# A change to a kernel

A Trainium2 kernel in Tile for eight cores. Each change is traced through the code before it is run; then its result is given, and at the end why.

## The inputs

From the reference program:

~~~python
D_MODEL = 2048
BATCH = 1
SEQ = 256
DEPTH = 1
GRID_W = 64
CTX_LEN = 256
MIX_WIDTH = D_MODEL
RWKV_WIDTH = D_MODEL // 2
RWKV_HEAD = 64
RWKV_HEADS = RWKV_WIDTH // RWKV_HEAD
W_LORA = 64
A_LORA = 64
G_LORA = 128
GMLP_WIDTH = MIX_WIDTH - RWKV_WIDTH
GMLP_GROUPS = 16
GMLP_GROUP = GMLP_WIDTH // GMLP_GROUPS
CHUNK = 128
D_FF = 5632
N_MOD = 9
RWKV_IN = 3 * RWKV_WIDTH + W_LORA + A_LORA + G_LORA
IN_WIDTH = RWKV_IN + 2 * GMLP_WIDTH
RWKV_SPLITS = (RWKV_WIDTH, 2 * RWKV_WIDTH, 3 * RWKV_WIDTH,
               3 * RWKV_WIDTH + W_LORA, 3 * RWKV_WIDTH + W_LORA + A_LORA)
ALPHA = (2.0 * DEPTH) ** 0.25
BETA = (8.0 * DEPTH) ** -0.25
LN_EPS = 1e-5
GN_EPS = 64e-5
kernel_name = "hymba_rwkv7_gmlp_macaron_deepnorm_dit"
_first_inputs = setup_float32
_narrow_inputs = setup_float32
~~~

The reference program's inputs, by name, type and shape, before any split over the cores:

~~~text
x: bfloat16 [1, 256, 2048]
c: bfloat16 [1, 2048]
ctx: bfloat16 [1, 256, 2048]
c_ctx: bfloat16 [2048]
w_ada: bfloat16 [1, 2048, 18432]
b_ada: bfloat16 [1, 18432]
ln_g: bfloat16 [1, 3, 2048]
ln_b: bfloat16 [1, 3, 2048]
ffn_a_wi: bfloat16 [1, 2048, 11264]
ffn_a_wo: bfloat16 [1, 5632, 2048]
ffn_b_wi: bfloat16 [1, 2048, 11264]
ffn_b_wo: bfloat16 [1, 5632, 2048]
w_in: bfloat16 [1, 2048, 5376]
mu_shift: bfloat16 [1, 3328]
w0: bfloat16 [1, 2, 1024]
w_up: bfloat16 [1, 2, 64, 1024]
a0: bfloat16 [1, 2, 1024]
a_up: bfloat16 [1, 2, 64, 1024]
g_up: bfloat16 [1, 128, 1024]
k_k: bfloat16 [1, 1024]
k_a: bfloat16 [1, 1024]
r_k: bfloat16 [1, 16, 64]
gn_g: bfloat16 [1, 1024]
gn_b: bfloat16 [1, 1024]
gm_ln_g: bfloat16 [1, 1024]
gm_ln_b: bfloat16 [1, 1024]
gm_ws: bfloat16 [1, 16, 128, 128]
gm_bs: bfloat16 [1, 16, 128]
w_out: bfloat16 [1, 2048, 2048]
~~~

## The kernel

This version passes the check below. Parts that the changes do not touch are left out, as marked.

~~~python
import ml_dtypes
import numpy as np
import concourse.bass as bass
from concourse import mybir
OP = mybir.AluOpType
AF = mybir.ActivationFunctionType
BF = mybir.dt.bfloat16
F32 = mybir.dt.float32
RG = [list(range(8))]
ALPHA = 2.0 ** 0.25
LN_EPS = 1e-5
GN_EPS = 64e-5
LOGW = -0.5 * float(np.exp(-0.5))
GELU_C = 0.7978845608028654
# ... lines 15 to 20 stand in the diff
    p = np.arange(128)
    ident = np.eye(128)
# ... lines 23 to 31 left out
        same = (a[:, None] >> (s + 1)) == (j[None, :] >> (s + 1))
# ... lines 33 to 45 left out
def kernel(tc, ins, outs):
    nc = tc.nc
    V, S, G, PE = nc.vector, nc.scalar, nc.gpsimd, nc.tensor
# ... lines 49 to 55 stand in the diff
            kw = {}
            if tag:
                kw["tag"] = tag
            if bufs:
                kw["bufs"] = bufs
            return pool.tile(shape, dt, name=name, **kw)
        cnt = [0]
        def ps(tag, bufs, shape=(128, 512), dt=F32):
            cnt[0] += 1
            return pp.tile(list(shape), dt, name=f"ps{cnt[0]}", tag=tag, bufs=bufs)
        def pf():
            return ps("ffn", 2)
# ... lines 68 to 72 left out
        def mm(out, lhsT, rhs, start, stop):
            PE.matmul(out, lhsT, rhs, start=start, stop=stop, skip_group_check=True)
        def tt(eng, out, a, b, op):
            eng.tensor_tensor(out, a, b, op=op)
        def after(a, b):
            tc.add_manual_dep(a.ins, b.ins.name, SYNC, reason="order")
# ... lines 79 to 84 left out
        def xchg2(outs_, in_, compute, **kw):
            with tc.collective(replica_groups=RG, shared_outs=outs_, sems=2) as cc:
                incs = []
                for half in range(2):
                    yield from compute(half)
# ... lines 90 to 92 left out
        def run(g, label=None):
            for x in g:
                if label is not None and x == label:
                    return
        def until(g, label):
            for x in g:
                if x == label:
                    return
                yield
        def chain(*gs):
            for g in gs:
                yield from g
        def both(a, b):
            live = [a, b]
            while live:
                for g in list(live):
                    if next(g, live) is live:
                        live.remove(g)
                    else:
                        yield
        def warm(n):
            pq = pf()
            for _ in range(n):
                mm(pq[:], ident, mks[:].rearrange("p m d j -> p (m d j)")[:, 0:512], True, True)
        def weave(main, filler, every=1, label=None):
            n = 0
            for x in main:
                if label is not None and x == label:
                    return
# ... lines 122 to 127 stand in the diff
            i = nc.sync.dma_start(out=out, in_=in_)
            if len(recent) >= depth[0]:
                after(i, recent[-depth[0]])
            recent.append(i)
            return i
# ... lines 133 to 137 left out
        S.dma_start(out=cst[:], in_=cdram[:, :])
# ... lines 139 to 145 left out
        S.dma_start(out=cT[:, 0, :], in_=ins["c"][0].rearrange("(p k) -> p k", k=16))
        S.dma_start(out=cT[:, 1, :], in_=ins["c_ctx"].rearrange("(p k) -> p k", k=16))
        wada_v = ins["w_ada"][0].rearrange("(p k) n -> p k n", k=16)
        wada = {}
        def load_wada(j):
            ts_ = []
            for kh in range(2):
                if j < 5:
                    t = st(f"wada{j}{kh}", [128, 8, 256], tag="wada", bufs=4)
                else:
                    t = st(f"wada{j}{kh}", [128, 8, 256], tag=f"w{'gu'[j % 2]}{(j - 5) // 2}{kh}")
                ld(t[:], wada_v[:, kh * 8:kh * 8 + 8, bass.ds(psp * 256 + j * 2048, 256)])
                ts_.append(t)
            wada[j] = ts_
        xin = {}
        def load_x(s):
            xin[s] = st(f"in_{s}", [128, 2, D], tag="in", bufs=2)
            for b in range(2):
                ld(xin[s][:, b], ins[s][0][b * 128:b * 128 + 128, :])
        bada = st("bada", [18, 128])
        bview = ins["b_ada"][0].rearrange("(j n) -> j n", j=9)
        for i in range(2):
            S.dma_start(out=bada[i * 9:i * 9 + 9, :], in_=bview[:, bass.ds(pact * 256 + i * 128, 128)])
# ... lines 169 to 171 left out
        def load_wi(nm, grps):
            wi = ins[f"ffn_{nm}_wi"][0].rearrange("(k p) n -> p k n", p=128)
            w = {}
            for grp in grps:
                for kh in range(2):
                    ks = slice(kh * 8, kh * 8 + 8)
                    if grp < 2:
                        for q, off in (("g", 0), ("u", 5632)):
                            w[q, grp, kh] = st(f"w{q}{nm}{grp}{kh}", [128, 8, 256], tag=f"w{q}{grp}{kh}")
                            ld(w[q, grp, kh][:], wi[:, ks, bass.ds(psp * FF + off + grp * 256, 256)])
                    else:
                        t = st(f"wt{nm}{kh}", [128, 8, 384], tag=f"wt{kh}")
                        ld(t[:, :, 0:192], wi[:, ks, bass.ds(psp * FF + 512, 192)])
                        ld(t[:, :, 192:256], wi[:, ks, bass.ds(psp * FF + 5632 + 640, 64)])
                        ld(t[:, :, 256:384], wi[:, ks, bass.ds(psp * FF + 5632 + 512, 128)])
                        w["t", kh] = t
            return w
        wo5 = st("wo5", [128, D])
# ... lines 190 to 192 left out
        def load_wo(nm):
            wo = ins[f"ffn_{nm}_wo"][0]
            o = []
            for kt in range(6):
                t = st(f"wo{nm}{kt}", [128, D], tag=f"wo{kt}") if kt < 5 else wo5
                n = 128 if kt < 5 else 64
                ld(t[0:n, :], wo[bass.ds(psp * FF + kt * 128, n), :])
                o.append(t)
            return o
        wA = load_wi("a", (0,))
        winv = ins["w_in"][0].rearrange("(k p) n -> p k n", p=128)
        win = {}
        def load_win(nm):
            off = {"wag": 3072, "k": 1024, "v": 2048, "r": 0, "u": 3328, "v2": 4352}[nm]
            if nm == "wag":
                win[nm] = st("win_wag", [128, 16, 256], tag="in", bufs=2)
                for kh in range(2):
                    ks = slice(kh * 8, kh * 8 + 8)
                    ld(win[nm][:, ks], winv[:, ks, off:off + 256])
            elif nm in ("u", "v2"):
                if "uv" not in win:
                    win["uv"] = st("win_uv", [128, 16, 256], tag="in", bufs=2)
                o = 0 if nm == "u" else 128
                win[nm] = win["uv"][:, :, o:o + 128]
                for kh in range(2):
                    ks = slice(kh * 8, kh * 8 + 8)
                    ld(win[nm][:, ks], winv[:, ks, bass.ds(psp * 128 + off, 128)])
            else:
                win[nm] = st(f"win_{nm}", [128, 16, 128], tag="wada", bufs=4)
                for kh in range(2):
                    ks = slice(kh * 8, kh * 8 + 8)
                    ld(win[nm][:, ks], winv[:, ks, bass.ds(psp * 128 + off, 128)])
# ... lines 225 to 228 left out
        G.memset(onesb[:], 1.0 / D)
# ... lines 230 to 232 left out
        PE.transpose(bT_ps[:], bada[:], ident[0:18, 0:18])
# ... lines 234 to 238 left out
        def params():
            prT_ps = ps("s1", 4, (128, 160), BF)
            PE.transpose(prT_ps[:, 0:64], prm[:], ident[0:64, 0:64])
            PE.transpose(prT_ps[:, 64:160], lnp[:], ident[0:96, 0:96])
# ... lines 243 to 265 left out
        mu3 = ins["mu_shift"][0][0:3072].rearrange("(m n) -> m n", m=3)
        prow(30, mu3[:, bass.ds(pact * 128, 128)])
        prow(33, ins["mu_shift"][0][3072:3328].rearrange("(m n) -> m n", m=2))
        prow(35, ins["w0"][0][:, bass.ds(pact * 128, 128)])
        prow(37, ins["a0"][0][:, bass.ds(pact * 128, 128)])
        for r, nm in ((39, "k_k"), (40, "k_a"), (42, "gn_g"), (43, "gn_b"), (18, "gm_ln_g"), (19, "gm_ln_b")):
            prow(r, ins[nm][0:1, bass.ds(pact * 128, 128)])
        prow(41, ins["r_k"].rearrange("a h n -> a (h n)")[:, bass.ds(pact * 128, 128)])
        lnp = st("lnp", [96, 128])
        for n, nm in enumerate(("ln_g", "ln_b")):
            S.dma_start(out=lnp[n * 48:n * 48 + 48, :], in_=ins[nm][0].rearrange("l (k p) -> (l k) p", p=128))
        modF = st("modF", [128, 9, 2, 16], F32)
        def do_mods(js, behind=None):
            for al in mods_of(js, behind):
                pass
            spread(js, al)
        def mods_of(js, behind=None):
            n = len(js)
            own = st(f"mo{js[0]}", [128, n, 2, 2], F32)
            for jj, j in enumerate(js):
                pm = pd()
                for i in range(2):
# ... lines 288 to 299 stand in the diff
        def spread(js, al):
            for jj, j in enumerate(js):
                for i in range(2):
                    V.tensor_copy(modF[:, j].rearrange("p s (r i) -> p s r i", i=2)[:, :, :, i],
                                  al[:, :, jj, i, :].rearrange("p r s -> p s r"))
        xT = {}
        xres = {}
        def do_transposes(s):
            xT[s] = st(f"xT_{s}", [128, 16, T], tag=f"h_{s}")
            for k in range(0, 16, 2):
                pt = ps("s1", 4, (128, 2, T), BF)
                for kk in range(2):
                    for b in range(2):
                        PE.transpose(pt[:, kk, b * 128:b * 128 + 128], xin[s][:, b, (k + kk) * 128:(k + kk + 1) * 128], ident)
# ... lines 314 to 317 left out
            xres[s] = st(f"xres_{s}", [128, 16, 32], tag=f"xres_{s}")
            V.tensor_copy(xres[s][:], xT[s][:, :, bass.ds(pdve * 32, 32)])
# ... lines 320 to 325 left out
        def silu_mul(nm, f, pq, n):
            a = st(f"act_{nm}{f}", [128, T], tag=f"act{f}", bufs=2 if f < 2 else 1) if n == 128 else act5
            th = st(f"th_{nm}{f}", [128, T], F32, tag="th", bufs=2)
            up = pq[:, 256:512] if n == 128 else pq[64:128, 0:256]
            S.activation(th[0:n], pq[0:n, 0:256], AF.Tanh, scale=0.5)
            V.scalar_tensor_tensor(th[0:n], th[0:n], 1.0, pq[0:n, 0:256], op0=OP.add, op1=OP.mult)
# ... lines 332 to 349 left out
        def up_last(w, h, nm, acts):
            pq = pf()
            for half in range(2):
                for k in range(16):
                    mm(r3(pq[:, half * 256:half * 256 + 256]), w["t", k // 8][:, k % 8, half * 256:half * 256 + 128], h(k), k == 0, k == 15)
                    if k % 4 == 3:
                        yield
            acts.append(silu_mul(nm, 4, pq, 128))
            pq = pf()
            for k in range(16):
                mm(r3(pq[:, 0:256]), w["t", k // 8][:, k % 8, 128:256], h(k), k == 0, k == 15)
                if k % 4 == 3:
                    yield
            acts.append(silu_mul(nm, 5, pq, 64))
            yield
        def up(w, h, nm, acts):
            yield from up_pair(w, h, nm, 0, acts)
            yield from up_pair(w, h, nm, 1, acts)
            yield from up_last(w, h, nm, acts)
        def down(o, acts, gate, nm, hs, got):
            part = st(f"part_{nm}", [128, 2, 8, 8, 32], tag=f"h_{hs}")
            got += [st(f"got_{nm}{half}", [128, 8, 8, 32], tag=f"got{half}") for half in range(2)]
            def compute(half):
                for d2 in range(4):
                    pq = pd() if d2 % 2 else pf()
                    for q in range(2):
                        dt_ = half * 8 + d2 * 2 + q
                        n = len(acts)
                        for kt in range(n):
                            mm(pq[:, q * 256:q * 256 + 256], o[kt][:, dt_ * 128:dt_ * 128 + 128], acts[kt], kt == 0, kt == n - 1)
                    for q in range(2):
                        dt_ = half * 8 + d2 * 2 + q
                        dst = part[:, half, :, d2 * 2 + q, :]
                        src = r3(pq[:, q * 256:q * 256 + 256])
                        if q == 0:
                            S.activation(dst, src, AF.Copy, scale=gate[:, dt_:dt_ + 1])
                        else:
                            V.tensor_scalar_mul(dst, src, gate[:, dt_:dt_ + 1])
                    yield
            yield from xchg2([g[:] for g in got], lambda half: part[:, half], compute, rearrange="R p S d t -> S p R d t")
# ... lines 390 to 399 left out
        def rsqrt(out, x, t, bits):
            V.tensor_scalar(out.bitcast(I32), x.bitcast(I32), -0.5, float(0x5F3759DF), op0=OP.mult, op1=OP.add)
            for _ in range(bits):
# ... lines 403 to 405 left out
        def lnorm(got, res, nm, out):
            y = st(f"y_{nm}", [128, 16, 32], F32, tag="k_RHS_" if nm == "ac" else "m_lw")
            yb = st(f"yb_{nm}", [128, 16, 2, 32], tag="k_WZ_" if nm == "ac" else "m_ex")
            stp = p1()
            for half in range(2):
                hs = slice(half * 8, half * 8 + 8)
# ... lines 412 to 419 stand in the diff
                warm(2)
            for k in range(16):
                mm(stp[:, 0:64], onesb[:], yb[:, k].rearrange("p a t -> p (a t)"), k == 0, k == 15)
            if nm == "wo":
# ... lines 424 to 441 stand in the diff
            ab = st(f"ab_{nm}", [128, 2, 16], F32)
            tt(V, ab[:, 0], lng(l), modF[:, 3 * m + 1, si, :], OP.mult)
# ... lines 444 to 446 left out
        def ln_next(got, res, nm0, ab, hs_, nm, out):
            own = st(f"ho_{nm}", [128, 16, 32], tag="ho")
            tm = None if nm == "1c" else st(f"tm_{nm}", [128, 16, 32], F32, tag="m_cf")
            h = st(f"h_{nm}", [128, 2, 8, 8, 32], tag=f"h_{hs_}")
            zs = []
            ln = lnorm(got, res, nm0, zs)
            def compute(half):
                for _ in ln:
                    yield
                    if len(zs) > half:
# ... lines 457 to 463 stand in the diff
            out["z"] = zs
            out["h"] = lambda k: h[:, k // 8, :, k % 8, :]
            yield
        def residual(z, l, nm):
            res = st(f"res_{nm}", [128, 16, 32], F32, tag="resx")
            for half in range(2):
                hs = slice(half * 8, half * 8 + 8)
                tt(G, res[:, hs], z[half], bt_(lng(l)[:, hs], 8), OP.mult)
            tt(G, res[:], res[:], bt_(lnb(l)), OP.add)
            return res
        diag = {}
        SEP = ("wa", "k")
        def make_diag(nm, row, kinds):
            n_ = len(kinds) + 1
            t = st(f"dg_{nm}_{n_}", [128, n_, 128]) if n_ == 3 and nm in SEP else st(f"dg_{nm}_{n_}", [128, 5, 128], tag=f"dg_{nm}")
            om = st(f"om_{nm}_{len(kinds)}", [128, len(kinds) + 1], F32)
# ... lines 480 to 485 left out
        rows = {"r": 30, "k": 31, "v": 32, "wa": 33, "g": 34}
        diags = {}
        def diags_x():
            for nm in ("wa", "k", "v", "r", "g"):
                diags[nm, "x"] = make_diag(nm, rows[nm], (0, 1, 2, 3))
        def diags_ctx():
            for nm in ("wa", "k", "v"):
                diags[nm, "ctx"] = make_diag(nm, rows[nm], (4, 5))
# ... lines 494 to 498 left out
        depth[0] = 3
        wA.update(load_wi("a", (1,)))
        load_x("ctx")
        wA.update(load_wi("a", (2,)))
        load_wada(2)
        woA = load_wo("a")
        load_wada(3)
        load_wada(4)
        ax, ac, gotx, gotc = [], [], [], []
        upx, upc = up(wA, hx0, "ax", ax), None
        run(upx, "pair")
        do_transposes("ctx")
        run(upx, "pair")
        hc0 = modulate0("ctx")
        run(upx)
        do_mods((2,))
        upc = up(wA, hc0, "ac", ac)
        run(upc, "pair")
        run(down(woA, ax, gates(0, 0, 0.25, "ax"), "ax", "x", gotx))
        do_mods((3, 4), last_gate[0])
        depth[0] = 2
        mks = st("mks", [128, 9, 2, 64])
        ld(mks[:].rearrange("p m d j -> p (m d j)"), mdram[:, :])
# ... lines 522 to 528 left out
        ld(wup[0:64], ins["w_up"][0].rearrange("d l n -> l d n")[:, :, bass.ds(psp * 128, 128)])
        ld(aup[64:128], ins["a_up"][0].rearrange("d l n -> l d n")[:, :, bass.ds(psp * 128, 128)])
        ld(gup[:], ins["g_up"][0][:, bass.ds(psp * 128, 128)])
        for nm in ("wag", "k", "v", "r", "u", "v2"):
            load_win(nm)
        depth[0] = 1
# ... lines 535 to 537 left out
        ld(wsn[:], ins["gm_ws"][0].rearrange("g p q -> p g q")[:, bass.ds(psp * 2, 2), :])
        bs2 = st("bs2", [2, 128])
        ld(bs2[:], ins["gm_bs"][0][bass.ds(psp * 2, 2), :])
        ab1x = affine_coef(0, 0, "1x", 1)
        ab1c = affine_coef(0, 1, "1c", 1)
        for _ in range(3):
            next(upc)
        LX = {}
        with tc.high_priority():
            run(ln_next(gotx, xres["x"], "ax", ab1x, "x", "1x", LX))
        run(upc)
        run(upc)
        h1x = LX["h"]
        def proj(h, nm):
            pq = pd()
            w = win["wag" if nm in ("wa", "g") else nm]
# ... lines 554 to 560 stand in the diff
            pad = pads[("wa", "k", "v", "r", "g").index(nm)]
            if s == "x":
                S.copy(pad[:, 1:5, 1:65], pq[:, 0:256].rearrange("p (r c) -> p r c", c=64))
                return [pad[:, 1:5, 1:65], pad[:, 1:5, 0:64], pad[:, 1:5, 2:66], pad[:, 0:4, 1:65], pad[:, 2:6, 1:65]]
            pad = pad[:].rearrange("p r c -> p (r c)")[:, 0:258]
            G.memset(pad[:, 0:258:257], 0.0)
            S.copy(pad[:, 1:257], pq[:, 0:256])
            return [pad[:, 1:257], pad[:, 0:256], pad[:, 2:258]]
        def shift(views, nm, s):
            o = pd() if nm in ("k", "v") else p1() if s == "ctx" else pf()
            dg = diags[nm, s]
            for n, v in enumerate(views):
                dst = o[:, 0:256].rearrange("p (r c) -> p r c", c=64) if s == "x" else o[:, 0:256]
                mm(dst, dg[:, n, :], v, n == 0, n == len(views) - 1)
# ... lines 575 to 584 left out
        for nm_, n_ in sizes:
            a_ = next(k for k in range(5) if free[k] >= n_)
# ... lines 587 to 589 left out
        def room(a):
            if a not in rooms:
                rooms[a] = st(f"room{a}", [128, D], tag=f"wo{a}")
            return rooms[a]
        def prep(h, s, R):
            isx = s == "x"
            wk = lambda nm, shape, dt=F32: st(f"{nm}_{s}", shape, dt, tag=f"m_{nm}")
            def keep(nm, shape, dt=BF):
# ... lines 598 to 602 left out
                    return v if len(ax) == 1 else v.rearrange(f"p ({' '.join(ax)}) -> p {' '.join(ax)}", **dict(zip(ax, shape[1:])))
                return st(f"{nm}_{s}", shape, dt, tag=f"k_{nm}_{s if nm in ('GT', 'H', 'eL') else ''}")[:]
# ... lines 605 to 623 stand in the diff
            for d in range(2):
                mm(zw[:, d * 256:d * 256 + 256], wup[:, d, :], twa[:], True, True)
            for d in range(2):
                mm(za[:, d * 256:d * 256 + 256], aup[:, d, :], twa[:], True, True)
# ... lines 628 to 647 stand in the diff
            eL = keep("eL", [128, 2, 4], F32)
            R["eL"] = eL
# ... lines 650 to 681 stand in the diff
                for d in range(2):
# ... lines 683 to 698 stand in the diff
            Ktt = keep("Ktt", [128, 2, 2, 128])
# ... lines 700 to 725 stand in the diff
            def bonus():
# ... lines 727 to 736 stand in the diff
                for hh in range(2):
# ... lines 738 to 754 left out
            v1 = lambda t: t.rearrange("p d h b j -> p (d h b j)")
# ... lines 756 to 793 stand in the diff
            cps = [(cp, slice(cp * 64, cp * 64 + 64)) for cp in range(2)]
# ... lines 795 to 800 left out
            more = rest()
# ... lines 802 to 810 left out
            for s_ in range(1, 6):
                m1s = []
                for d in range(2):
# ... lines 814 to 824 stand in the diff
                    for cp, c in cps:
                        mm(xq[c, 0:256], i64[c], f1(Qd[d][c]), True, False)
                    quad(xq, 0, M1, Qd[d], False)
                    if s_ < 5:
# ... lines 829 to 842 stand in the diff
            WZ = keep("WZ", [128, 8, 128])
            for half in range(2):
                wp = p1()
                for u4 in range(4):
# ... lines 847 to 853 stand in the diff
            for cp, c in cps:
                gp_ = p1()
                for u in range(8):
                    d, b = u // 4, u % 2
                    db, hs = d * 2 + b, hsl(u)
# ... lines 859 to 869 stand in the diff
                PT = Rt[:].rearrange("p d (b c t) -> p d b c t", c=2, t=64)
                YB = keep("YB", [128, 2, 2, 64], F32)
                for cp, c in cps:
# ... lines 873 to 876 left out
                    for hh in range(2):
                        hs = slice(hh * 64, hh * 64 + 64)
                        for b in range(2):
                            o = bk_[hs, 256 + b * 64:256 + b * 64 + 64]
                            for d in range(2):
                                u = d * 4 + hh * 2 + b
# ... lines 883 to 891 stand in the diff
        def gm_proj():
            qs = []
            gx = st("gx", [128, 2, T], F32, tag="m_ic")
            for nm in ("v2", "u"):
# ... lines 896 to 915 stand in the diff
            gcp = p1()
# ... lines 917 to 932 stand in the diff
            for g_ in range(2):
# ... lines 934 to 939 stand in the diff
            mm(mxp[:, 0:256].rearrange("p (b q) -> p b q", b=2), sel2, bs2[:].unsqueeze(1).broadcast_to([2, 2, 128]), True, False)
            for b in range(2):
# ... lines 942 to 948 stand in the diff
        gp = gm_proj()
        mods = []
        wout = {}
        def late_mods():
            for js in ((5,), (6, 7, 8)):
# ... lines 954 to 1007 stand in the diff
            if M.get(d) is None:
                V.tensor_copy(new[:], R["H"][:, cp, d, b, :])
            else:
                sp_ = p1()
# ... lines 1012 to 1030 stand in the diff
            for hh in range(2):
                hs = slice(hh * 64, hh * 64 + 64)
                for d in range(2):
                    mm(yp[hs, ch * 64:ch * 64 + 64], M0[d, ch][hs, :], Rx["PT"][hs, d, b, cp, :], d == 0, d == 1)
        yy = st("yy", [128, T], F32, tag="m_kk")
        tt(V, yy[:], yp[:, 0:256], Rx["YB"][:].rearrange("p b c t -> p (b c t)"), OP.add)
# ... lines 1037 to 1046 left out
        tt(V, yy[:], yy[:], Rx["g"][:], OP.mult)
        tt(V, yy[:], yy[:], gr[:], OP.mult)
        mix0 = st("mix0", [128, T])
        tt(V, mix0[:], yy[:], Rx["c2"][:], OP.add)
        goto, L2 = [], {}
        ab2 = affine_coef(1, 0, "2x", 2)
        run(down([wout[1], wout[0]], [mix1[:], mix0[:]], gates(1, 0, 1.0, "wo"), "wo", "x", goto))
        run(ln_next(goto, x1, "wo", ab2, "x", "2x", L2))
        h2 = L2["h"]
        ab, gotb, z3 = [], [], []
        run(up(wB, h2, "bx", ab))
        x2 = residual(L2["z"], 1, "2x")
        run(down(woB, ab, gates(2, 0, 0.25, "bx"), "bx", "x", gotb))
        run(lnorm(gotb, x2, "bx", z3))
# ... lines 1061 to 1067 left out
        for q in range(4):
            for i in range(4):
                PE.transpose(pt[q * 32:q * 32 + 32, i, :], ob[:, q * 4 + i, :], ident)
        fin = st("fin", [128, 512], tag="k_Ap_")
        V.tensor_copy(fin[:], pt[:].rearrange("p i c -> p (i c)"))
        fall = st("fall", [128, 8, 512], tag="in", bufs=2)
# ... lines 1074 to 1077 left out
~~~

## The check

Each version is built for the chip and then run in the instruction-level simulator with its race detector on. The run must end, and the outputs must be finite and agree with the reference within bounds. A version can fail by a data race, a semaphore race, a deadlock, NaN or inf, wrong values, a read of memory that it has not written, or a refusal by the build. The simulator fills memory that was never written with NaN and refuses most reads of bytes that still belong to an earlier tile. Tile gives a tile its slot at its first write; tiles of one tag take their slots in the order in which the code first writes them, while other ready work may be reordered; a deadlock over slots is found when the kernel is built. The race detector takes semaphore waits and drains, with what follows from them, as order. Queue order serves between TensorE's matmuls and transposes, except in the row-tile case below; on another engine it does not order a compute instruction's write after an earlier compute instruction's read, whatever the distance. It also counts as data races, when nothing orders them, two engines on one PSUM bank and 32-partition quadrant, reads included; two matmuls from different row tiles of one tiling mode into one bank and quadrant; and two Pool instructions in which different Q7 cores both read or both write the same 16 partitions, the cores being counted from each operand's start partition. A wait on an engine's compute instruction covers its earlier compute instructions. Most reads of SBUF or PSUM bytes last written under another tensor's name are refused, padding included.

## Change 1, to the kernel above

~~~diff
--- before.py
+++ after.py
@@ -15,6 +15,7 @@
 D = 2048
 FF = 704
 T = 256
+ORDER = ""
 def input_shard_spec():
     return {}
 def _consts():
@@ -49,7 +50,7 @@
     psp = nc.sync.partition_id()
     pact = nc.scalar.partition_id()
     pdve = nc.vector.partition_id()
-    FIXED = {mybir.EngineType.PE}
+    FIXED = {mybir.EngineType.PE, mybir.EngineType.DVE, mybir.EngineType.Activation}
     SYNC = mybir.DependencyInfo(mybir.DependencyClass.Sync, mybir.DependencyReason.DATA)
     with tc.sbuf_pool(name="sb", bufs=1) as pool, tc.psum_pool(name="ps", bufs=1) as pp:
         def st(name, shape, dt=BF, tag=None, bufs=None):
@@ -122,6 +123,11 @@
                 n += 1
                 if n % every == 0:
                     next(filler, None)
+        def order(streams):
+            for ch in ORDER:
+                next(streams[int(ch)], None)
+            for g in streams:
+                run(g)
         recent = []
         depth = [2]
         def ld(out, in_):
@@ -288,12 +294,14 @@
                     for k in range(16):
                         mm(pm[:, i * 2:i * 2 + 2], wada[j][k // 8][:, k % 8, i * 128:i * 128 + 128], csb[:, :, k], k == 0, k == 15)
                     yield
+                yield
                 bj = bT[:].rearrange("p (i j) -> p i j", j=9)[:, :, j:j + 1]
                 i_ = V.tensor_tensor(own[:, jj], pm[:, 0:4].rearrange("p (i s) -> p i s", s=2), bj.broadcast_to([128, 2, 2]), op=OP.add)
                 if behind is not None:
                     after(i_, behind)
                 if j % 3 == 1:
                     V.tensor_scalar_add(own[:, jj], own[:, jj], 1.0)
+                yield
             al = st(f"ma{js[0]}", [128, 8, n, 2, 2], F32)
             xchg(al[:], own[:], stream="mods", repeat="R p j i s -> S p R j i s")
             yield al
@@ -412,8 +420,11 @@
                 pq = p1()
                 for r in range(8):
                     mm(pq[:, 0:256], ident, got[half][:, r].rearrange("p d t -> p (d t)"), r == 0, r == 7)
+                yield
                 tt(V, y[:, hs], r3(pq[:, 0:256]), res[:, hs], OP.add)
+                yield
                 S.activation(yb[:, hs, 1, :], y[:, hs], AF.Square)
+                yield
                 V.tensor_copy(yb[:, hs, 0, :], y[:, hs])
                 yield
             if nm == "wo":
@@ -424,18 +435,26 @@
                 warm(14)
             yield
             sm = st(f"sm_{nm}", [128, 4, 32], F32, tag="sm")
+            yield
             V.tensor_copy(sm[:, 0], stp[:, 0:32])
+            yield
             tt(V, sm[:, 2], sm[:, 0], sm[:, 0], OP.mult)
+            yield
             V.scalar_tensor_tensor(sm[:, 1], stp[:, 32:64], LN_EPS / ALPHA ** 2, sm[:, 2], op0=OP.add, op1=OP.subtract)
+            yield
             rsqrt(sm[:, 3], sm[:, 1], sm[:, 2], 2)
             for half in range(2):
                 hs = slice(half * 8, half * 8 + 8)
+                yield
                 tt(V, y[:, hs], y[:, hs], bm_(sm[:, 0], 8), OP.subtract)
+                yield
                 if half == 1:
                     yield
             for half in range(2):
                 hs = slice(half * 8, half * 8 + 8)
+                yield
                 tt(V, y[:, hs], y[:, hs], bm_(sm[:, 3], 8), OP.mult)
+                yield
                 out.append(y[:, hs])
                 yield
         def affine_coef(l, si, nm, m):
@@ -457,7 +476,9 @@
                         break
                 hs = slice(half * 8, half * 8 + 8)
                 t = zs[half] if tm is None else tm[:, hs]
+                yield
                 tt(V, t, zs[half], bt_(ab[:, 0, hs], 8), OP.mult)
+                yield
                 tt(V, own[:, hs], t, bt_(ab[:, 1, hs], 8), OP.add)
                 yield
             yield from xchg2([h[:, 0], h[:, 1]], lambda half: own[:, half * 8:half * 8 + 8], compute, repeat="R p d t -> S p R d t")
@@ -554,7 +575,7 @@
             off = 128 if nm == "g" else 0
             for k in range(16):
                 mm(r3(pq[:, 0:256]), w[:, k, off:off + 128], h(k), k == 0, k == 15)
-                if k == 7:
+                if k % 4 == 3:
                     yield
             return pq
         def pad_of(pq, nm, s):
@@ -605,19 +626,29 @@
             p1 = (lambda dt=F32, n=512: ps("ffn", 2, (128, n), dt)) if isx else p1_
             views = {}
             for nm in ("wa", "k", "v", "r", "g") if isx else ("wa", "k", "v"):
-                views[nm] = pad_of((yield from proj(h, nm)), nm, s)
+                pq = yield from proj(h, nm)
+                views[nm] = pad_of(pq, nm, s)
                 yield nm
             wa = shift(views["wa"], "wa", s)
             twa = wk("twa", [128, T], BF)
+            yield
             S.activation(twa[0:64], wa[0:64], AF.Tanh)
+            yield
             S.copy(twa[64:128], wa[64:128])
+            yield
             k_ps = shift(views["k"], "k", s)
             sq = wk("sq", [128, T], BF)
+            yield
             S.activation(sq[:], k_ps, AF.Square, scale=col(39))
+            yield
             kk = wk("kk", [128, T])
+            yield
             V.tensor_scalar_mul(kk[:], k_ps, col(39))
+            yield
             xk = wk("xk", [128, T], BF)
+            yield
             S.copy(xk[:], k_ps)
+            yield
             yield "S"
             zw = p1()
             za = p1()
@@ -628,20 +659,32 @@
             lw = wk("lw", [128, 2, T])
             ic = wk("ic", [128, 2, T])
             for d in range(2):
+                yield
                 S.activation(lw[:, d, :], zw[:, d * 256:d * 256 + 256], AF.Tanh, bias=hb[:, d:d + 1], scale=0.5)
+                yield
             for d in range(2):
+                yield
                 S.activation(ic[:, d, :], za[:, d * 256:d * 256 + 256], AF.Tanh, bias=hb[:, 2 + d:3 + d], scale=0.5)
+                yield
+            yield
             V.tensor_scalar(fl(lw[:]), fl(lw[:]), 1.0, LOGW, op0=OP.add, op1=OP.mult)
+            yield
             v_ps = shift(views["v"], "v", s)
             xv = st(f"xv_{s}", [128, T], tag="k_xv", bufs=2)
+            yield
             S.copy(xv[:], v_ps)
+            yield
             yield "Z"
             ss = p1()
             mm(ss[:, 0:256], block, sq[:], True, True)
             nr = wk("nr", [128, T])
+            yield
             V.tensor_scalar_max(nr[:], ss[:, 0:256], 1e-24)
+            yield
             S.activation(nr[:], nr[:], AF.Ln)
+            yield
             S.activation(nr[:], nr[:], AF.Exp, scale=-0.5)
+            yield
             cf = wk("cf", [128, 2, T])
             ex = wk("ex", [128, 2, T])
             sm1 = smask[:].rearrange("p a b -> p (a b)")
@@ -650,32 +693,53 @@
             en = wk("en", [128, 2, T], BF)
             Ap = keep("Ap", [128, 2, T])
             exb = Ap
+            yield
             V.tensor_tensor_scan(cf[:, 0, :], sm1, lw[:, 0, :], 0.0, OP.mult, OP.add)
+            yield
             tt(V, ex[:, 0, :], cf[:, 0, :], lw[:, 0, :], OP.subtract)
+            yield
             S.activation(en[:, 0, :], cf[:, 0, :], AF.Exp, scale=-1.0)
+            yield
             S.activation(exb[:, 0, :], ex[:, 0, :], AF.Exp)
+            yield
             V.tensor_tensor_scan(cf[:, 1, :], sm1, lw[:, 1, :], 0.0, OP.mult, OP.add)
+            yield
             S.activation(eL[:], cf[:].rearrange("p d (c l) -> p d c l", l=64)[:, :, :, 63], AF.Exp)
+            yield
             c1 = cf[:, 1, :].rearrange("p (c l) -> p c l", l=64)
+            yield
             tt(V, ex[:, 1, :].rearrange("p (c l) -> p c l", l=64), c1[:, :, 63:64].broadcast_to([128, 4, 64]), c1, OP.subtract)
+            yield
             tt(V, cf[:, 1, :], ex[:, 1, :], lw[:, 1, :], OP.add)
+            yield
             S.activation(exb[:, 1, :], ex[:, 1, :], AF.Exp)
+            yield
             S.activation(en[:, 1, :], cf[:, 1, :], AF.Exp, scale=-1.0)
+            yield
             yield "A"
             Bn = keep("Bn", [128, 2, T])
             icn = Bn
             kdf = wk("kdf", [128, 2, T], BF)
             kkb = wk("kkb", [128, T], BF)
+            yield
             tt(V, kkb[:], kk[:], nr[:], OP.mult)
+            yield
             V.tensor_scalar(fl(icn[:]), fl(ic[:]), -0.5, -0.5, op0=OP.mult, op1=OP.add)
+            yield
             tt(V, icn[:], bc2(kkb[:]), icn[:], OP.mult)
+            yield
             tt(V, Ap[:], bc2(kkb[:]), exb[:], OP.mult)
+            yield
             tt(V, fl(Bn[:]), fl(icn[:]), fl(en[:]), OP.mult)
             yield
             G.tensor_scalar(fl(kdf[:]), fl(ic[:]), kac[:, 0:1], kac[:, 1:2], op0=OP.mult, op1=OP.add)
+            yield
             tt(G, kdf[:], kdf[:], bc2(xk[:]), OP.mult)
+            yield
             Kt = keep("Kt", [128, 2, T])
+            yield
             tt(V, fl(Kt[:]), fl(kdf[:]), fl(en[:]), OP.mult)
+            yield
             yield "B"
             def transposed():
                 pt = ps("s1", 4, (128, 4, 128), BF)
@@ -683,16 +747,21 @@
                     for b in range(2):
                         PE.transpose(pt[:, d * 2 + b, :], Ap[:, d, b * 128:b * 128 + 128], ident)
                 for hh in range(2):
+                    yield
                     S.copy(RHS[:, :, hh, :, 64:128], pt[:, :, hh * 64:hh * 64 + 64].rearrange("p (d b) k -> p d b k", d=2))
-                yield
+                    yield
+                yield "step"
                 pt = ps("s1", 4, (128, 8, 128), BF)
                 for d in range(2):
                     for b in range(2):
                         PE.transpose(pt[:, d * 2 + b, :], Bn[:, d, b * 128:b * 128 + 128], ident)
                         PE.transpose(pt[:, 4 + d * 2 + b, :], Kt[:, d, b * 128:b * 128 + 128], ident)
+                yield
                 S.copy(Bt[:].rearrange("p d b k -> p (d b) k"), pt[:, 0:4, :])
+                yield
                 S.copy(Ktt[:].rearrange("p d b k -> p (d b) k"), pt[:, 4:8, :])
                 yield
+                yield "step"
             RHS = keep("RHS", [128, 2, 2, 2, 128])
             Vt = keep("Vt", [128, 2, 128])
             Bt = keep("Bt", [128, 2, 2, 128])
@@ -700,26 +769,41 @@
             if isx:
                 r_ps = shift(views["r"], "r", s)
                 xr = wk("xr", [128, T], BF)
+                yield
                 S.copy(xr[:], r_ps)
+                yield
                 Rt = keep("Rt", [128, 2, T])
                 ei = Rt
+                yield
                 S.activation(fl(ei[:]), fl(cf[:]), AF.Exp)
+                yield
                 g_ps = shift(views["g"], "g", s)
                 sg = wk("sg", [128, T])
+                yield
                 S.activation(sg[:], g_ps, AF.Tanh, scale=0.5)
+                yield
                 sgb = st("sgb", [128, T], tag="m_twa")
+                yield
                 V.tensor_scalar(sgb[:], sg[:], 0.5, 0.5, op0=OP.mult, op1=OP.add)
+                yield
                 tt(V, Rt[:], bc2(xr[:]), ei[:], OP.mult)
                 yield
                 gp = pd()
                 mm(gp[:, 0:256], gup[:], sgb[:], True, True)
                 R["g"] = keep("gg", [128, T])
+                yield
                 S.copy(R["g"][:], gp[:, 0:256])
+                yield
                 rb = st("rb", [128, T], F32, tag="m_sg")
+                yield
                 tt(G, rb[:], kdf[:, 0, :], kdf[:, 1, :], OP.add)
+                yield
                 rbb = wk("rbb", [128, T], BF)
+                yield
                 V.tensor_scalar_mul(xr[:], xr[:], col(41))
+                yield
                 tt(G, rbb[:], rb[:], xr[:], OP.mult)
+                yield
                 yield "C"
             else:
                 yield "C"
@@ -727,10 +811,15 @@
                 bp = p1()
                 mm(bp[:, 0:256], block, rbb[:], True, True)
                 c2 = keep("c2", [128, T])
+                yield
                 tt(V, c2[:], bp[:, 0:256], xv[:], OP.mult)
+                yield
                 V.tensor_scalar_add(c2[:], c2[:], col(43))
+                yield
                 tt(V, c2[:], c2[:], R["g"][:], OP.mult)
+                yield
                 V.tensor_scalar_mul(R["g"][:], R["g"][:], col(42))
+                yield
                 R["c2"] = c2
             def prods(types):
                 banks = []
@@ -756,38 +845,56 @@
             q4 = lambda ap: ap.rearrange("p (d b j) -> p d b j", d=2, b=2)
             bk = prods([(Ap, Bn), (Bn, Ap)])
             for hh in range(2):
+                yield
                 tt(V, NT[:, :, hh], q4(bk[hh][:, 256:512]), mask(0, 2), OP.mult)
+                yield
                 tt(V, X[:, :, hh], q4(bk[hh][:, 0:256]), mask(2, 2), OP.mult)
+                yield
+            yield
             tt(V, v8(X[:]), v8(X[:]), i64b, OP.add)
+            yield
             for hh in range(2):
+                yield
                 tt(V, Q[:, :, hh], q4(bk[hh][:, 256:512]), mask(8, 2), OP.mult)
+                yield
+            yield
             tt(V, v8(Q[:]), v8(Q[:]), i64b, OP.add)
+            yield
             yield "D"
             def rest():
                 bk = prods([(Kt, Ap), (Bn, Rt)] if isx else [(Kt, Ap)])
                 for hh in range(2):
+                    yield
                     tt(V, LkT[:, :, hh], q4(bk[hh][:, 0:256]), mask(0, 2), OP.mult)
+                    yield
                     if isx:
+                        yield
                         tt(V, ArbT[:, :, hh], q4(bk[hh][:, 256:512]), mask(1, 2), OP.mult)
-                yield
+                        yield
+                yield "step"
                 yield from transposed()
                 pt = ps("s1", 4, (128, 2, 128))
                 for b in range(2):
                     mm(pt[:, b, :], xv[:, b * 128:b * 128 + 128], center, True, True)
+                yield
                 S.copy(Vt[:], pt[:])
                 yield
+                yield "step"
                 if isx:
                     bk = prods([(Kt, Rt)])
                     for hh in range(2):
+                        yield
                         tt(V, ArkT[:, :, hh], q4(bk[hh][:, 0:256]), mask(1, 2), OP.mult)
-                    yield
+                        yield
+                    yield "step"
                 lv_ps = p1()
                 each(lv_ps, u8(LkT), lambda u: Vt[:, u % 2, hsl(u)])
+                yield
                 S.copy(RHS[:].rearrange("p d h b k -> p (d h b) k")[:, :, 0:64], lv_ps[:].rearrange("p (u k) -> p u k", k=64))
                 yield
+                yield "step"
                 if isx:
-                    bonus()
-                    yield
+                    yield from bonus()
             if isx:
                 ArbT = keep("ArbT", [128, 2, 2, 2, 64])
                 ArkT = keep("ArkT", [128, 2, 2, 2, 64])
@@ -814,11 +921,12 @@
                     m1p = p1()
                     quad(m1p, 0, NT[:, d], Xd[d], True)
                     M1 = keep(f"M1{d}", [128, 2, 2, 64])
+                    yield
                     tt(V, f2(M1[:]), m1p[:, 0:256].rearrange("p (u j) -> p u j", j=64),
                        mks[:, 2 + s_, d:d + 1, :].broadcast_to([128, 4, 64]), OP.mult)
+                    yield
                     m1s.append(M1)
-                next(more, None)
-                yield
+                yield from until(more, "step")
                 for d in range(2):
                     M1 = m1s[d][:]
                     xq = p1()
@@ -829,14 +937,18 @@
                         Qn = keep(f"Q{d}{s_ % 2}", [128, 2, 2, 64])
                         quad(xq, 256, Qd[d], M1, True)
                         Xn = keep(f"X{d}{s_ % 2}", [128, 2, 2, 64])
+                        yield
                         tt(V, f1(Xn), xq[:, 256:512], f1(Xd[d]), OP.add)
+                        yield
                         Xd[d] = Xn
                     else:
                         Qn = QT[:, d]
+                    yield
                     S.copy(f1(Qn), xq[:, 0:256])
+                    yield
                     Qd[d] = Qn
                 yield
-            run(more)
+            yield from more
             Q = QT
             yield "E"
             RH = RHS[:].rearrange("p d h b k -> p (d h b) k")
@@ -847,7 +959,9 @@
                     u = half * 4 + u4
                     for cp, c in cps:
                         mm(wp[c, u4 * 128:u4 * 128 + 128], u8(Q)(u)[c], RH[c, u, :], True, True)
+                yield
                 (V.tensor_copy if half else S.copy)(WZ[:, half * 4:half * 4 + 4, :].rearrange("p u k -> p (u k)"), wp[:])
+                yield
             yield
             GT = keep("GT", [128, 2, 4, 64])
             H = keep("H", [128, 2, 2, 2, 64])
@@ -859,11 +973,15 @@
                     mm(gp_[hs, db * 64:db * 64 + 64], WZ[c, u, 64:128], Bt[c, d, b, hs], True, True)
                     mm(gp_[hs, 256 + db * 64:256 + db * 64 + 64], Bt[c, d, b, hs], WZ[c, u, 0:64], True, False)
                     mm(gp_[hs, 256 + db * 64:256 + db * 64 + 64], Ktt[c, d, b, hs], Vt[c, b, hs], False, True)
+                yield
                 tt(V, GT[:, cp], gp_[:, 0:256].rearrange("p (u k) -> p u k", k=64), i64.unsqueeze(1).broadcast_to([128, 4, 64]), OP.add)
+                yield
                 ev = eL[:].rearrange("p d (b c) -> p d b c", c=2)[:, :, :, cp:cp + 1]
                 for d in range(2):
+                    yield
                     tt(V, H[:, cp, d], gp_[:, 256 + d * 128:256 + d * 128 + 128].rearrange("p (u k) -> p u k", k=64),
                        ev[:, d].broadcast_to([128, 2, 64]), OP.mult)
+                    yield
             R["GT"], R["H"] = GT, H
             yield "F"
             if isx:
@@ -883,9 +1001,13 @@
                                 mm(o, WZ[c, u, 0:64], u8(ArbT)(u)[c], d == 0, False)
                                 mm(o, Vt[c, b, hs], u8(ArkT)(u)[c], False, d == 1)
                     for d in range(2):
+                        yield
                         tt(V, PT[:, d, :, cp, :], bk_[:, d * 128:d * 128 + 128].rearrange("p (b t) -> p b t", t=64),
                            Rt[:, d, :].rearrange("p (b c t) -> p b c t", c=2, t=64)[:, :, cp, :], OP.add)
+                        yield
+                    yield
                     V.tensor_copy(YB[:, :, cp, :], bk_[:, 256:384].rearrange("p (b t) -> p b t", t=64))
+                    yield
                 R["PT"], R["YB"] = PT, YB
             yield
         gel = {}
@@ -896,20 +1018,32 @@
                 pq = pd()
                 for k in range(16):
                     mm(r3(pq[:, 0:256]), win[nm][:, k, :], h1x(k), k == 0, k == 15)
+                    if k % 4 == 3:
+                        yield
                 n = 0 if nm == "v2" else 1
+                yield
                 S.copy(gx[:, n], pq[:, 0:256])
+                yield
                 q = st(f"gq_{nm}", [128, T], F32, tag="th", bufs=2)
+                yield
                 S.activation(q[:], pq[:, 0:256], AF.Square)
+                yield
                 qs.append((nm, n, q))
                 yield nm
             for nm, n, q in qs:
+                yield
                 V.tensor_scalar(q[:], q[:], 0.044715, 1.0, op0=OP.mult, op1=OP.add)
+                yield
                 tt(V, q[:], q[:], gx[:, n], OP.mult)
+                yield
                 S.activation(q[:], q[:], AF.Tanh, scale=GELU_C)
+                yield
             yield
             for nm, n, q in qs:
                 gel[nm] = st(f"go_{nm}", [128, T])
+                yield
                 V.scalar_tensor_tensor(gel[nm][:], q[:], 1.0, gx[:, n], op0=OP.add, op1=OP.mult)
+                yield
             yield
         mix1 = st("mix1", [128, T])
         def gm_mix():
@@ -917,16 +1051,23 @@
             mm(gcp[:, 0:256], center, gel["v2"][:], True, True)
             yield
             gsq = st("gsq", [128, T], tag="m_sq")
+            yield
             S.activation(gsq[:], gcp[:, 0:256], AF.Square)
             yield
             gvp = p1()
             mm(gvp[:, 0:256], block, gsq[:], True, True)
             grs = st("grs", [128, T], F32, tag="m_nr")
+            yield
             S.activation(grs[:], gvp[:, 0:256], AF.Ln, bias=epg[:], scale=1.0 / 64)
+            yield
             S.activation(grs[:], grs[:], AF.Exp, scale=-0.5)
+            yield
             gz = st("gz", [128, T], F32, tag="m_kk")
+            yield
             tt(V, gz[:], gcp[:, 0:256], grs[:], OP.mult)
+            yield
             gzb = st("gzb", [128, T], tag="go_v2")
+            yield
             V.tensor_scalar(gzb[:], gz[:], col(18), col(19), op0=OP.mult, op1=OP.add)
             yield
             pt = ps("s1", 4, (128, 4, 128), BF)
@@ -934,6 +1075,7 @@
                 PE.transpose(pt[:, g_, :], wsn[:, g_, :], ident)
                 PE.transpose(pt[:, 2 + g_, :], gzb[:, g_ * 128:g_ * 128 + 128], ident)
             wsT = st("wsT", [128, 4, 128], tag="xres_x")
+            yield
             V.tensor_copy(wsT[:], pt[:])
             yield
             mxp = p1()
@@ -942,7 +1084,9 @@
                 for g_ in range(2):
                     gs = slice(g_ * 64, g_ * 64 + 64)
                     mm(mxp[gs, b * 128:b * 128 + 128], wsT[:, 2 + b, gs], wsT[:, g_, :], False, True)
+            yield
             V.scalar_tensor_tensor(mix1[:], mxp[:, 0:256], 0.5, gel["u"][:], op0=OP.mult, op1=OP.mult)
+            yield
         Rx, Rc, LC = {}, {}, {}
         px = prep(h1x, "x", Rx)
         gac = gates(0, 1, 0.25, "ac")
@@ -954,54 +1098,8 @@
                 for al in mods_of(js):
                     yield
                 mods.append((js, al))
-            depth[0] = 2
-            wB.update(load_wi("b", (0, 1, 2)))
-            woB.extend(load_wo("b"))
-            yield
         lm = late_mods()
-        wB, woB = {}, []
-        diags_ctx()
-        with tc.manual_schedule(engines=FIXED):
-            run(down(woA, ac, gac, "ac", "ctx", gotc))
-            lc = ln_next(gotc, xres["ctx"], "ac", ab1c, "ctx", "1c", LC)
-            run(px, "wa")
-            with tc.high_priority():
-                next(lc)
-            run(px, "k")
-            with tc.high_priority():
-                next(lc)
-            next(px)
-            with tc.high_priority():
-                run(lc)
-            for nm in ("v", "r", "g", "S"):
-                run(px, nm)
-            run(gp, "v2")
-            run(px, "Z")
-            pc = prep(LC["h"], "ctx", Rc)
-            for nm in ("wa", "k", "v"):
-                run(pc, nm)
-            run(gp, "u")
-            run(pc, "S")
-            run(px, "A")
-            run(pc, "Z")
-            run(px, "C")
-            run(pc, "B")
-            for n in range(2):
-                wout[n] = st(f"wout{n}", [128, D], tag="wada", bufs=4)
-                ld(wout[n][:], ins["w_out"][0][bass.ds(psp * 128 + n * 1024, 128), :])
-            run(gp)
-            run(px, "D")
-            for _ in range(5):
-                next(px)
-                next(lm)
-            run(pc, "D")
-            weave(both(pc, px), lm)
-            run(lm)
-        run(gm_mix())
-        for m_ in mods:
-            spread(*m_)
-        x1 = residual(LX["z"], 0, "1x")
-        M = {}
+        M, M0 = {}, {}
         def step(d, chunk, R, nm):
             b, cp = chunk // 2, chunk % 2
             new = st(f"M_{nm}{d}{chunk}", [128, 64])
@@ -1012,19 +1110,33 @@
                 for hh in range(2):
                     hs = slice(hh * 64, hh * 64 + 64)
                     mm(sp_[hs, 0:64], R["GT"][hs, cp, d * 2 + b, :], M[d][hs, :], True, True)
+                yield
                 V.scalar_tensor_tensor(new[:], sp_[:, 0:64], R["eL"][:, d, chunk:chunk + 1], R["H"][:, cp, d, b, :],
                                        op0=OP.mult, op1=OP.add)
             M[d] = new
-        for i in range(4):
-            for d in range(2):
-                step(d, i if d == 0 else 3 - i, Rc, "c")
-        M0 = {}
-        for i in range(4):
-            for d in range(2):
-                ch = i if d == 0 else 3 - i
-                M0[d, ch] = M[d]
+            yield
+        def m_chain():
+            for i in range(4):
+                yield from both(step(0, i, Rc, "c"), step(1, 3 - i, Rc, "c"))
+            for i in range(4):
+                for d in range(2):
+                    M0[d, i if d == 0 else 3 - i] = M[d]
                 if i < 3:
-                    step(d, ch, Rx, "x")
+                    yield from both(step(0, i, Rx, "x"), step(1, 3 - i, Rx, "x"))
+        diags_ctx()
+        with tc.manual_schedule(engines=FIXED):
+            run(down(woA, ac, gac, "ac", "ctx", gotc))
+            lc = ln_next(gotc, xres["ctx"], "ac", ab1c, "ctx", "1c", LC)
+            order([lc, px, chain(gp, gm_mix()), prep(lambda k: LC["h"](k), "ctx", Rc), lm, m_chain()])
+        for n in range(2):
+            wout[n] = st(f"wout{n}", [128, D], tag="wada", bufs=4)
+            ld(wout[n][:], ins["w_out"][0][bass.ds(psp * 128 + n * 1024, 128), :])
+        depth[0] = 2
+        wB = load_wi("b", (0, 1, 2))
+        woB = load_wo("b")
+        for m_ in mods:
+            spread(*m_)
+        x1 = residual(LX["z"], 0, "1x")
         yp = p1()
         for ch in range(4):
             b, cp = ch // 2, ch % 2
~~~

### Trace

1. Hunks in order.
- `ORDER = ""` is a new module constant.
- `FIXED` grows from PE to PE, DVE and Activation.
- `order(streams)` is a new driver.
- `mods_of`, `lnorm`, `ln_next`, `proj`, `prep`, `transposed`, `rest`, `gm_proj` and `gm_mix` gain bare `yield`s. Marks inside `rest` become `"step"`, and `bonus` becomes a generator.
- The solve loop uses `until(more, "step")` and later `yield from more`.
- `late_mods` loses the wB and woB loads.
- `step` becomes a generator driven by `m_chain`.
- The hand-written interleaving becomes one `order([...])`. The `wout`, wB and woB loads move after the block.
- No shape, tag or bufs value changes.

2. What does `order` emit? `for ch in ORDER` makes no trip on the empty string. Then `run(g)` drains six streams in turn: `lc`, `px`, `gp` with `gm_mix`, the ctx prep, `lm`, `m_chain`. The program is sequential by stream, so each added `yield` changes nothing inside a stream.

3. Do the added yields break a consumer that counts them?
- `ln_next` loops `for _ in ln: yield` and breaks on `len(zs) > half`. For half 0 it passes the extra yields until the first `out.append`, then breaks at the next yield. For half 1 it resumes the same `ln`. No count is assumed.
- `do_mods` keeps the last `al`. The new bare yields deliver None earlier, but `yield al` is still the last one, in `late_mods` as well.
- `pq = yield from proj(h, nm)` receives the returned tile.
- `for _ in range(3): next(upc)` steps `up_last`, which is unchanged.

4. Is `rest` finished before RHS is read? For x its marks are: LkT and ArbT, two in `transposed`, Vt, ArkT, lv. That is six `"step"`s, then `bonus`. Trips s_ = 1 to 5 consume five. `until` returns out of its `for`, but `more` still holds the generator, so it is not closed. `yield from more` then emits the lv copy into RHS columns 0:64 and `bonus`, ahead of `RH = RHS[:]`. For ctx there are five marks, and the fifth trip emits lv. `R["c2"]` is set inside `bonus`, long before `Rx["c2"]` is used.

5. Does the ctx prep see its input? `prep(lambda k: LC["h"](k), ...)` looks up `LC["h"]` only when `proj` runs, and `lc` has been drained by then. Had ORDER interleaved the streams this would need care; with "" it does not.

6. With DVE and ACT in order, a slot must not wait for a read that comes later on a fixed engine, behind the waiting write or behind work that needs that write. Shared tags inside the block:
- `m_ic`: ic_x, then gx, then ic_ctx. The last readers of ic_x (`icn`, `kdf`) are in px, and gx is last read by the `gel` line, before pc.
- `m_sq`: sq_x, gsq, sq_ctx. `m_nr`: nr_x, grs, nr_ctx. `m_kk`: kk_x, gz, kk_ctx, and `yy` after the block. Each is read out before the next first write.
- `m_twa` (sgb) follows the zw and za matmuls. `m_sg` (rb) follows sgb's read of sg.
- `go_v2`: gzb is written after gcp has read `gel["v2"]`.
- `k_RHS_` and `k_WZ_` carry y_ac and yb_ac in lc, finished before any prep.

7. One tag does reach past the block. `y_ax` sits in `m_lw` and is kept as `LX["z"]`, while px writes `lw` under `m_lw`. The remaining reader is `x1 = residual(LX["z"], 0, "1x")`, after the block. Does in-order ACT now lock up at the `lw` activation? `residual` is entirely `tt(G, ...)`. Pool is not in FIXED, its inputs are y_ax and LN parameters, and its `resx` tile has no earlier printed owner. Ready Pool work may be issued ahead, which frees `m_lw`. Had it been on V, the cycle would be real.

8. A second crossing: `diags_ctx()` comes before the block, and `dg_v` of ctx shares tag `dg_v` with the x version, which px reads inside the block. `SEP` gives only wa and k a separate tile. The engine of `make_diag`'s writes is in omitted lines. The call stands outside `manual_schedule`, so the printed code does not place it in the fixed sequence. It remains a risk, not a shown cycle.

9. PSUM: px takes `p1` from `ffn`, 2 slots. zw and za fill both after wa has been read. `ss` comes after both Tanh pairs. m1p is read by V before the next m1p, and xq is drained by the add and the `S.copy`. gcp lives from center to gz in `gm_mix` with only gvp between, so it needs no later release.

10. The shared `pads`: ctx memsets columns 0 and 257 of the flat pad and overwrites what x uses as its border. All x shifts are earlier in code, and Tile tracks the reuse.

11. `m_chain`: for i = 0, `M.get(d)` is None, so H is copied. For i = 1 to 3, GT times M[d] is combined with eL. `both` interleaves d = 0 and d = 1, which share no M entry. In the x loop M0[0,i] and M0[1,3-i] are saved before the step, and i = 3 only saves. This matches the removed loops. Rx and Rc are complete, since px and the ctx prep are drained earlier.

12. Moved loads: wout takes `wada` slots, among whose last holders are win_k, win_v and win_r, all read in the block. wB takes the `w{q}{grp}{kh}` slots last held by wada5 to 8, read by `lm`. woB takes `wo{a}`, shared with the rooms; `yp` and `yy` need no woB data. `wB`, `woB` and `wout` are assigned before `down` and `up` use them.

13. Weighing: values are preserved, operands are the old ones, and Tile still derives the waits. The riskiest access is the write of `lw` into y_ax's slot under in-order ACT; `tt(G, res[:, hs], z[half], ...)` on unfixed Pool closes it. The residual danger is a deadlock through `dg_v`, which printed lines do not establish. The forecast is a pass.

Verdict before the run: it passes the check (chance of passing: 77 in 100).

### Result

The version passed the check.

## Why change 1 passed

A near version deadlocked:

~~~text
concourse.bass_interp.DeadlockException: Deadlock detected!
Tile wgb00_3238 (needed by I-3239, InstDMACopy from kernel.py::134) is waiting for a slot of tag 'wg00' of pool 'sb' (bufs=1); all of that tag's slots are held by wada60_1077.
Tile ps78_1839 (needed by I-1840, InstMatmult from kernel.py::75) is waiting for a slot of tag 'ffn' of pool 'ps' (bufs=2); all of that tag's slots are held by ps76_1805, ps77_1822.
If the tiles on a line above must be live at the same time, raise bufs= for their tag or give some of them another tag.
Core 0, ins I-1841, InstMatmult from kernel.py::75 deadlocked waiting for instruction I-1840, InstMatmult from kernel.py::75 to start in instruction I-1841
[cut]
~~~

From that version to this one:

~~~diff
--- before.py
+++ after.py
@@ -751,5 +751,5 @@
                     S.copy(RHS[:, :, hh, :, 64:128], pt[:, :, hh * 64:hh * 64 + 64].rearrange("p (d b) k -> p d b k", d=2))
                     yield
-                yield
+                yield "step"
                 pt = ps("s1", 4, (128, 8, 128), BF)
                 for d in range(2):
@@ -762,4 +762,5 @@
                 S.copy(Ktt[:].rearrange("p d b k -> p (d b) k"), pt[:, 4:8, :])
                 yield
+                yield "step"
             RHS = keep("RHS", [128, 2, 2, 2, 128])
             Vt = keep("Vt", [128, 2, 128])
@@ -871,5 +872,5 @@
                         tt(V, ArbT[:, :, hh], q4(bk[hh][:, 256:512]), mask(1, 2), OP.mult)
                         yield
-                yield
+                yield "step"
                 yield from transposed()
                 pt = ps("s1", 4, (128, 2, 128))
@@ -879,4 +880,5 @@
                 S.copy(Vt[:], pt[:])
                 yield
+                yield "step"
                 if isx:
                     bk = prods([(Kt, Rt)])
@@ -885,5 +887,5 @@
                         tt(V, ArkT[:, :, hh], q4(bk[hh][:, 0:256]), mask(1, 2), OP.mult)
                         yield
-                    yield
+                    yield "step"
                 lv_ps = p1()
                 each(lv_ps, u8(LkT), lambda u: Vt[:, u % 2, hsl(u)])
@@ -891,4 +893,5 @@
                 S.copy(RHS[:].rearrange("p d h b k -> p (d h b) k")[:, :, 0:64], lv_ps[:].rearrange("p (u k) -> p u k", k=64))
                 yield
+                yield "step"
                 if isx:
                     yield from bonus()
@@ -924,6 +927,5 @@
                     yield
                     m1s.append(M1)
-                next(more, None)
-                yield
+                yield from until(more, "step")
                 for d in range(2):
                     M1 = m1s[d][:]
@@ -947,5 +949,5 @@
                     Qd[d] = Qn
                 yield
-            run(more)
+            yield from more
             Q = QT
             yield "E"
~~~

The easiest place to break is the solve loop of `px`, where `p1` for x is `ps("ffn", 2, ...)`, so two banks. `rest` opens with `bk = prods(...)`, read as `bk[0]` and `bk[1]`, and each product `tt(V, LkT...)` now has a bare `yield` in front of it.

In the near version `next(more, None)` stopped at the first such `yield`: both `bk` banks were written and neither was read. The loop then emitted `xq = p1()`. The message shows ps78_1839 waiting for tag `ffn`, held by ps76_1805 and ps77_1822; these are likely `xq` and the two `bk` banks. The banks' readers come later in the code than `tt(V, f1(Xn), xq[:, 256:512], ...)`, and DVE is now in `FIXED`, so that add is ahead of them while it waits for `xq`. The `wgb00` line is likely a consequence: wada60's readers are in `lm`, drained after `px`.

Here `yield from until(more, "step")` passes the bare yields and returns at the `yield "step"` after the `LkT` and `ArbT` reads, so both banks can be released before `xq` needs one.

The rule, that a slot whose readers are on a fixed engine is freed only when that engine can reach them, comes from the code and the message.

On a chip. No chip run of this version is shown, and a pass in the simulator leaves that open.

The trace in hindsight. The forecast was right, but the trace missed the main risk. Step 2's "each added `yield` changes nothing inside a stream" is false as a general statement: `more` is stepped inside `px`, and with `next(more, None)` those yields deadlocked; the `"step"` marks keep the order. It is also false of `m_chain`, where the `yield` added in `step` lets `both` emit the matmuls of both directions ahead of their `V.scalar_tensor_tensor` lines; no value depends on that order. Step 3's "steps `up_last`" is not borne out by the printed lines: they show one `run(upc, "pair")` before the three `next(upc)` calls, which points to the second `up_pair`; neither generator is changed. Step 4 counts the marks correctly (six for x, five for ctx) but uses them only for RHS and `bonus`. Step 9 names two `ffn` slots and omits the `bk` pair, at least one of which must be read out before `xq` takes a slot.

Step 7's "Had it been on V, the cycle would be real" is unsupported (not run): `residual` is called outside `manual_schedule`. Step 8 rested on left-out lines; the pass settles that `dg_v` does not deadlock. Step 9's `gcp` claim also leans on the outer `p1` that `gm_mix` calls, whose definition is left out.

To carry over. When yields are added inside a generator that another loop steps with `next`, check that each stop falls after the readers of every PSUM bank the generator has written, or that the tag has slots enough for those banks and for what is written before their readers, above all when the reading engine's order is fixed.
